# A change to a kernel

A Trainium2 kernel in raw Bass. Each change is traced through the code before it is run; then its result is given, and at the end why.

## The inputs

From the reference program:

~~~python
D_MODEL = 2048
BATCH = 1
SEQ = 256
DEPTH = 1
DN_HEADS = 16
DN_DK = 128
DN_DV = 128
DN_CONV = 4
DN_CHUNK = 64
DN_QK = DN_HEADS * DN_DK
DN_V = DN_HEADS * DN_DV
DA_HEADS = 16
DA_HEAD_DIM = 64
DA_V_DIM = 2 * DA_HEAD_DIM
DA_QK = DA_HEADS * 2 * DA_HEAD_DIM
DA_V = DA_HEADS * DA_V_DIM
Q_BLOCK = 128
D_FF = -(-8 * D_MODEL // (3 * 256)) * 256
DEEPNORM_ALPHA = (2 * DEPTH) ** 0.25
DEEPNORM_BETA = (8 * DEPTH) ** -0.25
LN_EPS = 1e-5
RMS_EPS = 1e-6
IN_SIZES = (DN_QK, DN_QK, DN_V, DN_V, DN_HEADS, DN_HEADS, DA_QK, DA_QK, DA_V, D_MODEL, D_MODEL)
D_IN = sum(IN_SIZES)
kernel_name = 'hybrid_gdn_diffattn_alibi_deepnorm'
_drawn_inputs = setup_inputs
def setup_inputs(seed: int = 0) -> dict:
    key = jax.random.key(seed)
    ks = jax.random.split(key, 16)
    f32 = jnp.float32
    bounds = _partition_bounds()
    def dense(k, shape, fan_in, gain=1.0):
        return jax.random.normal(k, shape, f32) * (gain * fan_in ** -0.5)
    col_scale = np.ones((D_IN,), np.float32)
    col_scale[bounds[2]:bounds[3]] = DEEPNORM_BETA
    col_scale[bounds[8]:bounds[9]] = DEEPNORM_BETA
    x = jax.random.normal(ks[0], (BATCH, SEQ, D_MODEL), f32)
    w_in = dense(ks[1], (DEPTH, D_MODEL, D_IN), D_MODEL) * jnp.asarray(col_scale)
    conv_w = dense(ks[2], (DEPTH, DN_CONV, 2 * DN_QK + DN_V), DN_CONV)
    a_log = jnp.log(jax.random.uniform(ks[3], (DEPTH, DN_HEADS), f32, 1.0, 16.0))
    dt = jnp.exp(jax.random.uniform(ks[4], (DEPTH, DN_HEADS), f32, math.log(1e-3), math.log(1e-1)))
    dt_bias = dt + jnp.log(-jnp.expm1(-dt))
    dn_norm_w = 1.0 + 0.02 * jax.random.normal(ks[5], (DEPTH, DN_DV), f32)
    da_lambda = 0.1 * jax.random.normal(ks[6], (DEPTH, 4, DA_HEAD_DIM), f32)
    da_norm_w = 1.0 + 0.02 * jax.random.normal(ks[7], (DEPTH, DA_V_DIM), f32)
    w_branch_a = dense(ks[8], (DEPTH, DN_V, D_MODEL), DN_V, DEEPNORM_BETA)
    w_branch_b = dense(ks[9], (DEPTH, DA_V, D_MODEL), DA_V, DEEPNORM_BETA)
    w_out = dense(ks[10], (DEPTH, D_MODEL, D_MODEL), D_MODEL, DEEPNORM_BETA)
    ln_g = 1.0 + 0.02 * jax.random.normal(ks[11], (DEPTH, 2, D_MODEL), f32)
    ln_b = 0.02 * jax.random.normal(ks[12], (DEPTH, 2, D_MODEL), f32)
    w_gate = dense(ks[13], (DEPTH, D_MODEL, D_FF), D_MODEL, DEEPNORM_BETA)
    w_up = dense(ks[14], (DEPTH, D_MODEL, D_FF), D_MODEL, DEEPNORM_BETA)
    w_down = dense(ks[15], (DEPTH, D_FF, D_MODEL), D_FF, DEEPNORM_BETA)
    return {'x': x, 'w_in': w_in, 'conv_w': conv_w, 'a_log': a_log, 'dt_bias': dt_bias,
            'dn_norm_w': dn_norm_w, 'da_lambda': da_lambda, 'da_norm_w': da_norm_w,
            'w_branch_a': w_branch_a, 'w_branch_b': w_branch_b, 'w_out': w_out,
            'ln_g': ln_g, 'ln_b': ln_b, 'w_gate': w_gate, 'w_up': w_up, 'w_down': w_down}
def setup_inputs(seed=0):
    import zlib
    import numpy as np
    out = dict(_drawn_inputs(seed))
    spreads = {}
    factors = {'a_log': 3.048, 'dn_norm_w': 8.0, 'da_lambda': 3.354, 'da_norm_w': 8.0}
    for name, (base, spread) in spreads.items():
        noise = np.random.default_rng([zlib.crc32(name.encode()), seed]).standard_normal(out[name].shape)
        drawn = base * np.exp(spread * noise) if base else spread * noise
        out[name] = __import__('jax').numpy.asarray(drawn.astype(out[name].dtype))
    for name, factor in factors.items():
        out[name] = (out[name] * factor).astype(out[name].dtype)
    return out
~~~

## The kernel

This version passes the check below. Parts that the changes do not touch are left out, as marked.

~~~python
import math
from contextlib import ExitStack
import numpy as np
import concourse.bass as bass
from concourse import mybir
F32 = mybir.dt.float32
I32 = mybir.dt.int32
F32R = mybir.dt.float32r
ALU = mybir.AluOpType
ACT = mybir.ActivationFunctionType
X = mybir.AxisListType.X
P = 128
D = 2048
SEQ = 256
TOK = SEQ // P
KC = D // P
HEADS = 16
HB = 4
NB = HEADS // HB
CH = 64
SB = 32
CONV = 4
D_FF = -(-8 * D // (3 * 256)) * 256
NG = 512
TK = 2
CONV_SLOTS = [(8, 10), (16, 18), (24, 26)]
DA_TURN = [{19: 5, 20: 2, 21: 5, 22: 4}, {25: 3, 26: 4, 28: 4, 29: 3, 30: 2}]
DA_TURN_FIRST = [{s: 2 for s in range(8, 16)}, {s: 2 for s in range(16, 24)}]
HEAD_SLOTS = [0, 6, 12, 18]
PV_SLOTS = [5, 11, 17, 23]
OH_SLOTS = [9, 15, 21, 27]
OT2_SLOTS = [10, 16, 22, 28]
CONV_LINKS, BUILD_LINKS, SCAN_LINKS, DA_LINKS = 12, 14, 7, 25
OT_SLOTS = (12, 14)
TURN = range(1, 7)
TURN_HI = 8
GAIN = (11, 13)
XP = [(0, 2), (2, 4), (4, 8), (8, 12), (12, 16)]
HALVED = 2
ROWS = range(2, 6)
WARM = 2
LATE_LO = 4
ROUNDS = 5
TPG = KC // TK
RING = 4
AHEAD = 3
ALPHA = 2.0 ** 0.25
LAMBDA_INIT = 0.8 - 0.6 * math.exp(0.0)
LN_EPS = 1e-5
RMS_EPS = 1e-6
FG = D_FF // NG
PIECES = [(0, 4), (4, 8), (8, FG)]
BODY = 4 * TPG
N_DN, N_DA = 0, NB * BODY
N_GB = N_DA + NB * BODY
N_BR = N_GB + BODY
N_OUT = N_BR + 2 * BODY
N_FFN = N_OUT + BODY
N_TILES = N_FFN + 2 * TPG * FG + 4 * (D_FF // P // TK)
LEVELS = 6
CONST = {}
_at = 0
for _n, _w in [("ident", P), ("after", P), ("same", P), ("upto", CH), ("eye", CH), ("incl", CH),
               ("pairs", CH), ("level", LEVELS * CH), ("negdist", 3 * P), ("slopes", HEADS)]:
    CONST[_n] = (_at, _at + _w)
    _at += _w
NCONST = _at
PARAM = {}
# ... lines 69 to 72 left out
NPARAM = _at
SC = {"beta": (0, 8), "eg": (8, 16), "tail": (16, 24), "g": (24, 32), "glo": (32, 40)}
NSC = 40
NCUR = 24
DS = {"e": (0, 8), "rinv": (8, 16), "rk": (16, 24), "ss": (24, 32), "qs": (32, 40), "os": (40, 48), "rs": (48, 56)}
NDS = 56
def build(nc, xT, xrow, weights, w_ab, consts, early, params, lam_in, ln_in, out):
    ctx = ExitStack()
    def sb(name, shape, dt=F32):
        return ctx.enter_context(nc.sbuf_tensor(name, shape, dt))
    def sem(name):
        return ctx.enter_context(nc.semaphore(name))
    with ctx:
# ... lines 86 to 88 left out
        def tmp(name, shape):
            return dn.enter_context(nc.sbuf_tensor(name, shape, F32))
        cT = tmp("cT", [P, 3, HB, SEQ])
        decm = tmp("decm", [P, 8, P])
        AT = tmp("AT", [P, 8, P])
        QKT = tmp("QKT", [P, 8, P])
        TTf = tmp("TTf", [P, 8, P])
        T = tmp("T", [P, 8, CH])
# ... lines 97 to 105 left out
        S = tmp("S", [P, HB, P])
        zs = tmp("zs", [P, 2, NG])
        g_hi, g_lo = (dn.enter_context(nc.sbuf_tensor(n, [P, 8, P], F32R)) for n in ("g_hi", "g_lo"))
        g_r = dn.enter_context(nc.sbuf_tensor("g_r", [P, TOK * HEADS], F32R))
# ... lines 110 to 123 left out
        sm = sb("sm", [P, 72])
# ... lines 125 to 135 left out
        vda = sb("vda", [P, TOK, NG])
        soft = sb("soft", [P, 9 * P])
        pr = soft[:, 0:6 * P].rearrange("p (m n) -> p m n", m=2)
        pT = soft[:, 6 * P:9 * P]
        ln_flat = scal[:, :, :].rearrange("p j n -> p (j n)")
        ln_rows = ln_flat[0:SB, 0:P]
        lnT = ln_flat[:, P:P + SB]
        turned = soft[:, 0:4 * SEQ].rearrange("p (c s) -> p c s", c=4)
        oh = sb("oh", [P, TOK, P])
        pg = [[ctx.enter_context(nc.psum_tensor(f"pg{a}{t}", [P, NG], F32)) for t in range(TOK)] for a in range(2)]
        B = [ctx.enter_context(nc.psum_tensor(f"B{i}", [P, NG], F32)) for i in range(4)]
        def c(name):
            a, b = CONST[name]
            return cst[:, a:b]
        def s_(name):
            a, b = SC[name]
            return cur[:, a:b]
        ident = c("ident")
        B4 = [b[:, :].rearrange("p (h d) -> p h d", h=HB) for b in B]
        B8 = [b[:, :].rearrange("p (h d) -> p h d", h=8) for b in B]
        C8 = [b[:, 0:8 * SB].rearrange("p (h d) -> p h d", h=8) for b in B]
        def conv_bank(kind, half):
            return B[1 if kind == 0 and half else 0]
        def bc(ap, n):
            return ap.unsqueeze(2).broadcast_to([P, ap.shape[1], n])
        def rep(ap, m):
            return ap.unsqueeze(1).broadcast_to([P, m, ap.shape[1]])
        def d_(name):
            a, b = DS[name]
            return dsm[:, a:b]
        def by_body(ap):
            return ap.rearrange("p (j h) -> p j h", h=HB)
        def flat(ap):
            return ap.rearrange("p a b -> p (a b)")
        def units(buf):
            return buf[:, :, :, :].rearrange("p t h d -> p (t h) d")
        xt4 = [cT[:, 0], cT[:, 1], cT[:, 2], flat(units(vn)).rearrange("p (h s) -> p h s", h=HB)]
        xres = [b[:, :, :].rearrange("p h s -> p (h s)").rearrange("p (t n) -> p t n", t=TOK) for b in (qT, kT)]
        w_first = flat(AT[:, :, :])[:, 0:NG].rearrange("p (k c) -> p k c", c=2 * HEADS)
        w_ab2 = act_a[:, 0, 0:4, :].rearrange("p a b -> p (a b)").rearrange("p (k c) -> p k c", c=4 * HEADS)
        warm = flat(TTf[:, :, :])
        def xt(a, b):
            return xt4[a // 4][:, a % 4:a % 4 + b - a, :]
        xf = [b[:, t, :].rearrange("p (q s) -> p q s", q=4) for b in (hraw, vda) for t in range(TOK)]
        vr8, vn8, od8 = units(vr), units(vn), units(od)
        zs8 = zs[:, :, :].rearrange("p t n -> p (t n)").rearrange("p (i d) -> p i d", d=P)
        def ring(r):
            return whi[:, r], wlo[:, r]
        def stay(i):
            return [flat(act_b[:, f, 4 * i:4 * i + 4, :]).rearrange("p (k n) -> p k n", k=TK) for f in range(2)]
        def out_at(q):
            return stay(q) if q < RING else ring(q - RING)
        def ffn_at(f):
            return ring(f % RING) if f < RING or f >= TPG else stay(f - RING)
        LAST = 2 * (FG - 8)
        def end_at(s):
            return stay(s - 3 * LAST) if 3 * LAST <= s < 3 * LAST + 2 else ring(s % RING)
# ... lines 193 to 220 left out
        N = {n: sem(n) for n in once + counted}
        class Chain:
            def __init__(self, eng, sm_, base=0):
                self.eng, self.sem, self.base, self.n = eng, sm_, base, 0
            def mark(self, ins):
                self.n += 1
                ins.then_inc(self.sem, 1)
                return self.base + self.n
            def until(self, count):
                self.eng.wait_ge(self.sem, count)
            def __call__(self, ins):
                self.until(self.mark(ins))
        def hi(buf, k, n, t0=0, t1=SEQ):
            return buf[:, 0, bass.ds(k, n), t0:t1]
        def lo(buf, k, n, t0=0, t1=SEQ):
            return buf[:, 1, bass.ds(k, n), t0:t1]
        def ffn_walk(eng, up, down):
# ... lines 238 to 258 left out
        def _(sp):
            def x_in(i):
                a, b = XP[i]
                sp.dma_start(xt(a, b), xT[a // 4, :, a % 4:a % 4 + b - a, :]).then_inc(xt_full[i], 16)
            def w_in(i):
                if i < HALVED:
                    sp.dma_start(raw[:, i, 0], weights[i][:, 0:NG]).then_inc(half_full[i], 16)
                    sp.dma_start(raw[:, i, 1], weights[i][:, NG:2 * NG]).then_inc(raw_full[i], 16)
                else:
                    sp.dma_start(raw[:, i].rearrange("p k n -> p (k n)"), weights[i]).then_inc(raw_full[i], 16)
# ... lines 269 to 274 left out
            def later(m, rs=range(RING)):
                for r in rs:
                    sp.wait_ge(hi_done, RING * m + r - RING + 1)
                    sp.wait_ge(lo_done, RING * m + r - RING + 1)
                    sp.dma_start(raw[:, r].rearrange("p k n -> p (k n)"),
                                 weights[bass.ds(RING * m + r, 1)].rearrange("o p n -> (o p) n")
                                 ).then_inc(raw_full[r], 16)
# ... lines 282 to 284 left out
            sp.dma_start(par[:, :], params).then_inc(const_full, 16)
            sp.dma_start(vda[:, 0, 0:4 * CH], lam_in).then_inc(const_full, 16)
            later(1, range(2, RING))
            with sp.Fori(2, out_m) as m:
                later(m)
            sp.wait_ge(N["dve_oT2"], 1 + HEADS)
            sp.dma_start(ln_rows, ln_in[0, 0, :, :].rearrange("a (c p) -> (a c) p", p=P)).then_inc(lnT_full, 16)
            for g in range(2):
# ... lines 293 to 316 left out
        def _(pe):
            def mm(o, l, r, start=True, stop=True):
                return nc.tensor.matmul(o, l, r, start=start, stop=stop)
            def early_tile(n):
# ... lines 321 to 350 left out
            def half_tile(m, at, x, k0, pair, t, first, last):
                pe.wait_ge(hi_done, m + 1)
                pe.wait_ge(lo_done, m + 1)
                for k in range(TK):
                    xh = x[:, 0, k0 + k, t * P:(t + 1) * P]
                    xl = x[:, 1, k0 + k, t * P:(t + 1) * P]
                    mm(pg[pair][t][:, :], xh, at[0][:, k, :], first and k == 0, False)
                    mm(pg[pair][t][:, :], xh, at[1][:, k, :], False, False)
                    end = mm(pg[pair][t][:, :], xl, at[0][:, k, :], False, last and k == TK - 1)
                return end
# ... lines 361 to 387 left out
            def x_ready(s):
                need = {4: 4, 6: 5}
                if s in need:
                    pe.wait_ge(x_hi, need[s])
                    pe.wait_ge(x_lo, need[s])
            def turn_conv(j, kind, half):
# ... lines 394 to 397 left out
                if kind == 1 and half == 0:
                    pe.wait_ge(N["dve_oT"], 1 + 2 * j)
                if kind == 2 and half == 0:
                    pe.wait_ge(N["dve_v"], 1 + 2 * j + 2)
# ... lines 402 to 407 left out
            def dn_conv(j, s):
                for kind, slots in enumerate(CONV_SLOTS):
                    for half in range(2):
                        if s == (slots[0] if kind == 0 else slots[half]):
                            turn_conv(j, kind, half)
            def waits_end():
                pe.sem_inc(N["pe_passed"], 1)
            def sub(q):
                return slice(q * SB, (q + 1) * SB)
            def dn_build(j, s):
# ... lines 418 to 491 left out
                if s == 28:
                    pe.wait_ge(N["act_silu"], 1 + 3 * j + 3)
                    for t in range(TOK):
                        for h in range(HB):
                            last = mm(B4[3 * t][:, h, :], cT[:, 0, h, t * P:(t + 1) * P], cT[:, 2, h, t * P:(t + 1) * P])
                        last.then_inc(N["pe_kq"], 1)
            def dn_scan(j, s, alone=False):
                if s == 0:
                    pe.wait_ge(N["act_x21"], 1 + j + 1)
# ... lines 501 to 513 left out
                if s == 2:
                    pe.wait_ge(N["act_s"], 1 + j + 1)
                    for h in range(HB):
                        mm(B4[1][:, h, :], cT[:, 0, h, P:SEQ], S[:, h, :])
                        last = mm(B4[0][:, h, :], cT[:, 2, h, P:SEQ], S[:, h, :])
                    last.then_inc(N["pe_ks"], 1)
                if s == 3:
# ... lines 521 to 524 left out
                if s == 4:
# ... lines 526 to 529 left out
                    last.then_inc(N["pe_o1"], 1)
                    for t in range(TOK):
                        for h in range(HB):
                            last = nc.tensor.transpose(B4[t][:, h, :], cT[:, 2, h, t * P:(t + 1) * P], ident)
                    last.then_inc(N["pe_qtok"], 1)
                if s in OT_SLOTS:
                    t = OT_SLOTS.index(s)
                    pe.wait_ge(N["dve_oh"], 1 + 2 * j + t + 1)
                    if not alone:
                        pe.wait_ge(N["dve_conv"], 1 + 6 * (j + 1) + 2)
                        pe.wait_ge(N["dve_oT"], 1 + 2 * j + t)
                    for h in range(HB):
                        last = nc.tensor.transpose(B4[2 + t if alone else 0][:, h, :], od[:, t, h, :], ident)
                    last.then_inc(N["pe_oT"], 1)
            def da_mix(j, s):
                for h, s0 in enumerate(HEAD_SLOTS):
                    if s == PV_SLOTS[h]:
                        pe.wait_ge(N["act_pT"], 1 + HB * j + h + 1)
                        mm(B[3][:, 0:P], pT[:, 0:P], vda[:, 0, h * P:(h + 1) * P])
                        mm(B[3][:, P:2 * P], pT[:, P:2 * P], vda[:, 0, h * P:(h + 1) * P], True, False)
                        mm(B[3][:, P:2 * P], pT[:, 2 * P:3 * P], vda[:, 1, h * P:(h + 1) * P], False, True
                           ).then_inc(N["pe_pv"], 1)
                for h, s0 in enumerate(HEAD_SLOTS):
                    if s == s0:
                        pe.wait_ge(N["dve_qkT"], 1 + 2 * j + 2)
                        pe.wait_ge(N["dve_s1"], 1 + HB * j + h)
                        pe.wait_ge(N["dve_oT"], 1 + 2 * NB)
                        for t in range(TOK):
                            for m in range(2):
                                a = slice(m * CH, (m + 1) * CH)
                                last = mm(B[1 + m][:, t * P:t * P + (t + 1) * P],
                                          qT[a, h, t * P:(t + 1) * P], kT[a, h, 0:(t + 1) * P])
                        last.then_inc(N["pe_s"], 1)
                    if s == s0 + 4:
                        pe.wait_ge(N["dve_pd"], 1 + HB * j + h + 1)
                        pe.wait_ge(N["dve_oh2"], 1 + HB * j + h)
                        pe.wait_ge(N["dve_oT"], 1 + 2 * NB)
                        for i in range(3):
                            last = nc.tensor.transpose(B[3][:, i * P:(i + 1) * P], pr[:, 0, i * P:(i + 1) * P], ident)
                        last.then_inc(N["pe_pT"], 1)
                for h in range(HB):
                    if s == OT2_SLOTS[h]:
                        pe.wait_ge(N["dve_oh2"], 1 + HB * j + h + 1)
                        pe.wait_ge(N["dve_oT2"], 1 + HB * j + h)
                        pe.wait_ge(N["dve_oT"], 1 + 2 * NB)
                        for t in range(TOK):
                            last = nc.tensor.transpose(B[0][:, t * P:(t + 1) * P], oh[:, t, :], ident)
                        last.then_inc(N["pe_oT2"], 1)
            def turn_rows(cnt, n):
                pe.wait_ge(N["dve_m"], 1 + cnt + 1)
                pe.wait_ge(N["dve_mT"], 1 + cnt)
                for t in range(TOK):
                    for i in range(4):
                        last = nc.tensor.transpose(B4[t][:, i, :], hraw[:, t, i * P:(i + 1) * P], ident)
                last.then_inc(N["pe_mT"], 1)
            def body(n, g, a, mixes=(), before=None):
                for i in range(4):
                    pair = i % 2
                    pe.wait_ge(evac[pair], g + i // 2)
                    for q in range(TPG):
                        s = i * TPG + q
                        if before:
                            before(s)
                        gemm_tile(n + s, s, a, TK * q, pair, q == TPG - 1)
                        for mix in mixes:
                            mix(s)
# ... lines 596 to 599 left out
            with pe.Fori(1, NB) as j:
                body(j * BODY, 2 * j, act_x, [lambda s: dn_scan(j - 1, s), lambda s: dn_conv(j, s),
                                              lambda s: dn_build(j, s)])
            body(N_DA, 2 * NB, act_x, [lambda s: dn_scan(NB - 1, s, True)])
            with pe.Fori(1, NB) as j:
                body(N_DA + j * BODY, 2 * NB + 2 * j, act_x, [lambda s: da_mix(j - 1, s)])
            body(N_GB, 4 * NB, act_x, [lambda s: da_mix(NB - 1, s)])
            def first_up(n, g):
                pe.wait_ge(evac[0], g)
                for t in range(TOK):
                    for f in range(TPG):
# ... lines 611 to 617 left out
                        if t == 1:
                            end.then_inc(tile_used, 1)
            def pair_of_groups(n, g, regs, x1=False):
                if x1:
                    first_up(n, g)
                for i in range(1 if x1 else 0, 2):
                    pe.wait_ge(evac[i], g)
                    for q in range(TPG):
                        gemm_tile(n + i * TPG + q, q, regs[i], TK * q, i, q == TPG - 1)
            pe.wait_ge(N["dve_oT2"], 1 + HEADS)
            g0 = 4 * NB + 2
            pair_of_groups(N_BR, g0, (act_a, act_b))
            with pe.Fori(1, NB) as j:
                pair_of_groups(N_BR + 2 * TPG * j, g0 + j, (act_a, act_b))
            def merged_ready(s):
                if s in (0, TPG - 2):
                    pe.wait_ge(N["dve_mT"], 1 + NB - (s == 0))
            def turn_x1(t, cq):
                i = 4 * t + cq
                pe.wait_ge(N["act_xn"], i + 1)
                if i >= 4:
                    pe.wait_ge(N["act_x1f"], i - 3)
                for q in range(4):
                    last = nc.tensor.transpose(B4[i % 4][:, q, :],
                                               y[:, t, (4 * cq + q) * P:(4 * cq + q + 1) * P], ident)
                last.then_inc(N["pe_x1T"], 1)
# ... lines 644 to 662 left out
            def up(n, g, cnt, place, cq=None):
                pair_of_groups(n, g, (act_a, act_a), isinstance(n, int) and n == N_FFN)
# ... lines 665 to 686 left out
        def _(act):
            def copy(o, i, scale=1.0):
                return nc.scalar.activation(o, i, ACT.Copy, scale=scale)
            def split(n, s):
                if isinstance(n, int) and n + s + AHEAD >= N_TILES:
                    return
                rounds, r = divmod(s + AHEAD, RING)
                act.wait_ge(raw_full[r], (16 // RING) * n + 16 * (rounds + 1))
                act.wait_ge(tile_used, n + s)
                copy(whi[:, r], raw[:, r]).then_inc(hi_done, 1)
            def split_to(m, used, at):
                act.wait_ge(raw_full[m % RING], 16 * (m // RING + 1))
                act.wait_ge(tile_used, used)
                copy(at[0], raw[:, m % RING]).then_inc(hi_done, 1)
            def x_in(i):
                a, b = XP[i]
                act.wait_ge(xt_full[i], 16)
                copy(act_x[:, 0, a:b, :], xt(a, b)).then_inc(x_hi, 1)
            def w_in(i):
                if i < HALVED:
                    act.wait_ge(half_full[i], 16)
                    copy(whi[:, i, 0], raw[:, i, 0]).then_inc(first_hi, 1)
                    act.wait_ge(raw_full[i], 16)
                    copy(whi[:, i, 1], raw[:, i, 1]).then_inc(hi_done, 1)
                else:
                    act.wait_ge(raw_full[i], 16)
                    copy(whi[:, i], raw[:, i]).then_inc(hi_done, 1)
            for i in range(AHEAD):
                x_in(i)
                w_in(i)
            x_in(3)
            def prologue(s):
                if s == 0:
                    x_in(4)
                    act.wait_ge(ab_full, 16)
                    copy(w_ab2[:, :, 0:2 * HEADS], w_first).then_inc(N["act_ab2"], 1)
                if s == 5:
                    act.wait_ge(N["pe_ab"], 1)
# ... lines 725 to 748 left out
            def rows_out(pair, dst, func=ACT.Copy, scale=1.0):
                for t in range(TOK):
                    last = nc.scalar.activation(dst(t), pg[pair][t][:, :], func, scale=scale)
                last.then_inc(evac[pair], 1)
            def dn_evac(n, i, j):
                act.wait_ge(tile_used, n)
                if i < 3:
                    act.wait_ge(N["pe_conv"], 1 + 6 * j + 2 * i)
                    rows_out(i % 2, lambda t: hraw[:, t, :])
                else:
                    act.wait_ge(N["dve_oh"], 1 + 2 * j)
                    rows_out(1, lambda t: zs[:, t, :], ACT.Silu)
# ... lines 761 to 776 left out
            def dn_build(j, s):
# ... lines 778 to 808 left out
                if s == 27:
# ... lines 810 to 813 left out
                    copy(Pm[CH:P, 0:HB, :], B8[1][CH:P, 0:HB, :])
                    copy(Pm[0:CH, HB:8, :], B8[1][0:CH, HB:8, :]).then_inc(N["act_p21"], 1)
                if s == 28:
                    act.wait_ge(N["pe_x21"], 1 + j + 1)
                    copy(TTf[0:CH, 0:HB, CH:P], B8[2][0:CH, 0:HB, :], -1.0)
                    copy(TTf[0:CH, HB:8, CH:P], B8[1][0:CH, 0:HB, :], -1.0).then_inc(N["act_x21"], 1)
            def dn_scan(j, s, alone=False):
                if s == 1:
                    act.wait_ge(N["pe_so"], 1 + 2 * j + 1)
                    copy(S[:, :, :], B4[2]).then_inc(N["act_s"], 1)
                    act.wait_ge(N["pe_so"], 1 + 2 * j + 2)
                    copy(od[:, 0], B4[3]).then_inc(N["act_o0"], 1)
                if s == 5:
                    act.wait_ge(N["dve_o1"], 1 + j + 1)
# ... lines 828 to 832 left out
                if s - 1 in OT_SLOTS:
                    t = OT_SLOTS.index(s - 1)
                    act.wait_ge(N["pe_oT"], 1 + 2 * j + t + 1)
                    copy(hi(act_a, HB * j, HB, t * P, (t + 1) * P), B4[2 + t if alone else 0]).then_inc(N["act_oT"], 1)
            def body(n, evac_fn, mixes=()):
                for s in range(BODY):
                    split(n, s)
                    for mix in mixes:
                        mix(s)
                    if s % TPG == TPG - 1:
                        evac_fn(n + s + 1, s // TPG)
# ... lines 844 to 847 left out
            def da_evac(n, i, j, first):
# ... lines 849 to 857 left out
                if what == "v":
                    act.wait_ge(N["pe_pv"], 1 + HB * j)
                    rows_out(i % 2, lambda t: vda[:, t, :])
                if what == "g":
                    act.wait_ge(N["dve_oT"], 1 + 2 * NB)
                    rows_out(i % 2, lambda t: gates[:, 0, t, bass.ds(NG * j, NG)])
            def da_mix(j, s):
                for h, s0 in enumerate(HEAD_SLOTS):
                    if s == s0 + 1:
                        act.wait_ge(N["dve_mx"], 1 + HB * j + h + 1)
                        for r, (a, b) in enumerate([(0, P), (P, 3 * P)]):
                            for m in range(2):
                                i = 2 * r + m
                                last = nc.scalar.activation(pr[:, m, a:b], pr[:, m, a:b], ACT.Exp,
                                                            bias=sm[:, 28 + i:29 + i], accum_out=sm[:, 32 + i:33 + i])
                        last.then_inc(N["act_exp"], 1)
                for h, s0 in enumerate(HEAD_SLOTS):
                    if s == PV_SLOTS[h]:
                        act.wait_ge(N["pe_pv"], 1 + HB * j + h + 1)
                        for t in range(TOK):
                            last = nc.scalar.activation(pr[:, 1, t * P:(t + 1) * P], B[3][:, t * P:(t + 1) * P],
                                                        ACT.Square, accum_out=sm[:, 40 + t:41 + t])
                        last.then_inc(N["act_oss"], 1)
                    if s == s0 + 4:
                        act.wait_ge(N["pe_pT"], 1 + HB * j + h + 1)
                        act.wait_ge(N["pe_pv"], 1 + HB * j + h)
                        copy(pT[:, :], B[3][:, 0:3 * P]).then_inc(N["act_pT"], 1)
                    if s == OT2_SLOTS[h]:
                        act.wait_ge(N["pe_oT2"], 1 + HB * j + h + 1)
                        copy(hi(act_b, HB * j + h, 1), B[0][:, 0:SEQ].unsqueeze(1)).then_inc(N["act_oT2"], 1)
            body(N_DA, lambda n, i: da_evac(n, i, 0, True),
                 [lambda s: dn_scan(NB - 1, s, True)])
            with act.Fori(1, NB) as j:
                body(N_DA + BODY * j, lambda n, i: da_evac(n, i, j, False),
                     [lambda s: da_mix(j - 1, s)])
            def gb_evac(n, i):
                act.wait_ge(tile_used, n)
                rows_out(i % 2, lambda t: gates[:, 1, t, NG * i:NG * i + NG], ACT.Copy if i < 2 else ACT.Sigmoid)
            def gates_late(s):
                if 24 <= s < 30:
                    a, i = divmod(s - 24, 4)
                    if s == 24:
                        act.wait_ge(evac[0], 4 * NB + 2)
                        act.wait_ge(evac[1], 4 * NB + 1)
                    g = gates[:, a, :, NG * i:NG * i + NG]
                    nc.scalar.activation(g, g, ACT.Sigmoid).then_inc(N["act_sig"], 1)
            body(N_GB, gb_evac, [lambda s: da_mix(NB - 1, s), gates_late])
            def turn_rows(n, place):
                buf, k = place
                act.wait_ge(N["pe_mT"], 1 + n + 1)
                for t in range(TOK):
                    copy(hi(buf, k, 4, t * P, (t + 1) * P), B4[t]).then_inc(N["act_mT"], 1)
            def split_turned(n, place):
                act.wait_ge(N["dve_turn"], 1 + n + 1)
                copy(hi(*place, 4), turned).then_inc(N["act_mT"], 2)
            def pair_of_groups(n, after):
                for s in range(2 * TPG):
                    split(n, s)
                    if s == TURN_HI and after:
                        after()
# ... lines 918 to 920 left out
            def normalize(i, t, cq):
                act.wait_ge(N["act_var"], TOK * i + t + 1)
                yv = y[:, t, cq * NG:(cq + 1) * NG]
                nc.scalar.activation(yv, yv, ACT.Identity, bias=sm[:, 60 + t:61 + t], scale=sm[:, 58 + t:59 + t]
                                     ).then_inc(N["act_xn"], 1)
            def gain_x1(t, cq):
                i = 4 * t + cq
                act.wait_ge(N["pe_x1T"], i + 1)
                if i == 0:
                    act.wait_ge(N["dve_lnT"], 1)
                if i >= 4:
                    act.wait_ge(N["dve_x1T"], i - 3)
                for q in range(4):
                    k = 4 * cq + q
                    last = nc.scalar.activation(xf[i % 4][:, q, :], B4[i % 4][:, q, :], ACT.Identity,
                                                bias=lnT[:, KC + k:KC + k + 1], scale=lnT[:, k:k + 1])
                last.then_inc(N["act_x1f"], 1)
            def round_x1(t, cq):
                i = 4 * t + cq
                act.wait_ge(N["act_x1f"], i + 1)
                copy(act_a[:, 0, 4 * cq:4 * cq + 4, t * P:(t + 1) * P], xf[i % 4]).then_inc(N["act_x1T"], 1)
            def split_ffn(f):
                split_to(N_FFN + f, N_FFN + f - TPG + 1, ffn_at(f))
# ... lines 944 to 992 left out
            def down(piece, n, g, tiles, buf, cnt, place):
                for s in range(4 * tiles):
                    if piece < 2:
                        split(n, s)
                    elif s + AHEAD < 4 * tiles:
                        split_to(n + s + AHEAD, n + min(s, 3 * tiles), end_at(s + AHEAD))
                    if piece < 2 and s == TURN_HI:
                        split_turned(cnt - 2, place)
                    if piece == 2 and s == 1:
                        turn_rows(1, place)
                    if piece == 2 and s == 3 * tiles:
                        nc.scalar.activation(sm[:, 66:67], sm[:, 56:57], ACT.Sqrt)
            ffn_walk(act, up, down)
            for t in range(TOK):
                act.wait_ge(N["dve_var"], t + 1)
                nc.scalar.activation(sm[:, 58 + t:59 + t], sm[:, 56 + t:57 + t], ACT.Sqrt).then_inc(N["act_root"], 1)
        @block.gpsimd
        def _(pool):
            G = nc.gpsimd
# ... lines 1012 to 1014 left out
            def root(o, x):
                a = half[:, 0:x.shape[1]]
                for i in range(3):
                    ch(G.tensor_tensor(a, o, o, ALU.mult))
                    ch(G.tensor_tensor(a, a, x, ALU.mult))
                    ch(G.tensor_scalar(a, a, -0.5, 1.5, ALU.mult, ALU.add))
                    last = G.tensor_tensor(o, a, o, ALU.mult)
                    if i < 2:
                        ch(last)
                return last
# ... lines 1025 to 1032 left out
            for i in range(HEADS):
                pool.wait_ge(N["dve_os"], 1 + i + 1)
                root(sm[:, 48:50], sm[:, 42:44]).then_inc(N["pool_os"], 1)
        @block.vector
        def _(dve):
            V = nc.vector
            def tt(o, a, b, op):
                return V.tensor_tensor(o, a, b, op)
            def ts(o, a, s1, op0, s2=None, op1=None):
                if op1 is None:
                    return V.tensor_scalar(o, a, s1, None, op0)
                return V.tensor_scalar(o, a, s1, s2, op0, op1)
            def stt(o, a, s, b, op0, op1):
                return V.scalar_tensor_tensor(out=o, in0=a, scalar=s, in1=b, op0=op0, op1=op1)
            def seed(o, x):
                return ts(o.bitcast(I32), x.bitcast(I32), -0.5, ALU.mult, float(0x5F3759DF), ALU.add)
            def split(n, s):
                if isinstance(n, int) and n + s + AHEAD >= N_TILES:
                    return
                r = (s + AHEAD) % RING
                dve.wait_ge(hi_done, n + s + AHEAD + 1)
                dve.wait_ge(tile_used, n + s)
                tt(wlo[:, r], raw[:, r], whi[:, r], ALU.subtract).then_inc(lo_done, 1)
            def split_to(m, used, at):
                dve.wait_ge(hi_done, m + 1)
                dve.wait_ge(tile_used, used)
                tt(at[1], raw[:, m % RING], at[0], ALU.subtract).then_inc(lo_done, 1)
# ... lines 1060 to 1063 left out
            def x_in(i):
                a, b = XP[i]
                dve.wait_ge(x_hi, i + 1)
                tt(act_x[:, 1, a:b, :], xt(a, b), act_x[:, 0, a:b, :], ALU.subtract).then_inc(x_lo, 1)
            def w_in(i):
                if i < HALVED:
                    dve.wait_ge(first_hi, i + 1)
                    tt(wlo[:, i, 0], raw[:, i, 0], whi[:, i, 0], ALU.subtract).then_inc(first_lo, 1)
                    dve.wait_ge(hi_done, i + 1)
                    tt(wlo[:, i, 1], raw[:, i, 1], whi[:, i, 1], ALU.subtract).then_inc(lo_done, 1)
                else:
                    dve.wait_ge(hi_done, i + 1)
                    tt(wlo[:, i], raw[:, i], whi[:, i], ALU.subtract).then_inc(lo_done, 1)
# ... lines 1077 to 1080 left out
            def prologue(s):
# ... lines 1082 to 1102 left out
                    V.tensor_copy(after_r[:, :], c("after"))
# ... lines 1104 to 1107 left out
                if s == 5:
                    dve.wait_ge(const_full, 48)
                    dve.wait_ge(N["pe_abT"], 1)
                    for t in range(TOK):
                        pro(tt(pz[:, 0, t * HEADS:(t + 1) * HEADS], B[1][:, 32 * t + HEADS:32 * t + 2 * HEADS], par[:, slice(*PARAM["dt"])],
                               ALU.add))
                    stt(pz[:, 1, :], pz[:, 0, :], -1.0, pz[:, 0, :], ALU.mult, ALU.max).then_inc(N["dve_sc0"], 1)
                    dve.wait_ge(N["act_pro"], 1)
                    e, r, r2 = pz[:, 1, :], pz[:, 2, :], g_all[:, :]
# ... lines 1117 to 1142 left out
                if s == 7:
                    dve.wait_ge(N["dve_g"], 2)
                    tt(g_hi[:, :, :], rep(c("same"), 8), bc(gcur[:, 0:8], P), ALU.mult)
                    tt(g_lo[:, :, :], rep(c("same"), 8), bc(gcur[:, 8:16], P), ALU.mult).then_inc(N["rows"], 1)
                if s == 12:
                    dve.wait_ge(N["act_tot"], 1)
            def g_next(j):
                dve.wait_ge(N["rows"], 1 + j)
                V.tensor_copy(gcur[:, :].unsqueeze(1), scal[:, bass.ds(j, 1), NCUR:NSC]).then_inc(N["dve_g"], 1)
# ... lines 1152 to 1174 left out
            def dn_build(j, s, ch):
# ... lines 1176 to 1179 left out
                if s == 13:
                    dve.wait_ge(N["act_sqk"], 1 + j + 1)
                    tt(ktail[:, :, :], B4[3], bc(s_("tail")[:, 0:HB], P), ALU.mult).then_inc(N["dve_ktail"], 1)
                    ch(V.tensor_reduce(d_("ss"), QKT[:, :, :], X, ALU.add))
                    ch(ts(d_("ss"), d_("ss"), RMS_EPS, ALU.add))
# ... lines 1185 to 1224 left out
                if s in (20, 22):
                    t = (s - 20) // 2
                    dve.wait_ge(N["pe_v"], 1 + 2 * j + t + 1)
                    if t == 0:
                        dve.wait_ge(N["pool_rinv"], 1 + j + 1)
                    tt(vr[:, t], B4[0], bc(d_("rinv")[:, HB * t:HB * (t + 1)], P), ALU.mult).then_inc(N["dve_v"], 1)
                if s in (28, 29):
                    t = s - 28
                    dve.wait_ge(N["pe_kq"], 1 + 2 * j + t + 1)
                    tt(QKT[:, 4 * t:4 * t + 4, :], B4[3 * t], decm[:, 4 * t:4 * t + 4, :], ALU.mult
                       ).then_inc(N["dve_qk"], 1)
            def dn_scan(j, s, ch, alone=False):
                if s in (0, 3):
                    t = s // 3
                    dve.wait_ge(N["pe_z"], 1 + 2 * j + t + 1)
                    tt(vn[:, t], B4[1 + t], bc(d_("e")[:, HB * t:HB * (t + 1)], P), ALU.mult).then_inc(N["dve_vn"], 1)
                if s == 2:
                    dve.wait_ge(N["pe_ks"], 1 + j + 1)
# ... lines 1243 to 1267 left out
                if s - 1 in OT_SLOTS:
                    t = OT_SLOTS.index(s - 1)
                    dve.wait_ge(N["act_oT"], 1 + 2 * j + t + 1)
                    tt(lo(act_a, HB * j, HB, t * P, (t + 1) * P), B4[2 + t if alone else 0],
                       hi(act_a, HB * j, HB, t * P, (t + 1) * P), ALU.subtract).then_inc(N["dve_oT"], 1)
            def body(n, mixes=()):
                for s in range(BODY):
                    split(n, s)
                    for mix in mixes:
                        mix(s)
            def chained(name, base, fn, j, links, slots=BODY, **more):
                ch = Chain(dve, N[name], 1 + base)
                def run(s):
                    fn(j, s, ch, **more)
                    if s == slots - 1:
                        assert ch.n == links, (name, ch.n)
                return run
# ... lines 1285 to 1289 left out
            def da_mix(j, s, ch):
# ... lines 1291 to 1294 left out
                for h, s0 in enumerate(HEAD_SLOTS):
                    if s == s0:
                        dve.wait_ge(N["pe_s"], 1 + HB * j + h + 1)
                        dve.wait_ge(N["act_oss"], 1 + HB * j + h)
                        for m in range(2):
                            ins = stt(pr[:, m, :], c("negdist"), sm[:, 44 + h:45 + h], B[1 + m][:, 0:3 * P],
                                      ALU.mult, ALU.add)
                        ins.then_inc(N["dve_s1"], 1)
                        dve.wait_ge(N["dve_s1"], 1 + HB * j + h + 1)
                        V.tensor_reduce(sm[:, 24:26], pr[:, :, 0:P], X, ALU.max)
                        ch(V.tensor_reduce(sm[:, 26:28], pr[:, :, P:3 * P], X, ALU.max))
                        ts(sm[:, 28:32], sm[:, 24:28], -1.0, ALU.mult).then_inc(N["dve_mx"], 1)
                    if s == s0 + 2:
                        dve.wait_ge(N["act_exp"], 1 + HB * j + h + 1)
                        ch(V.reciprocal(sm[:, 36:40], sm[:, 32:36]))
                        ch(ts(sm[:, 37:40:2], sm[:, 37:40:2], lam[:, 0:1], ALU.mult))
                        for r, (a, b) in enumerate([(0, P), (P, 3 * P)]):
                            ins = ts(pr[:, 1, a:b], pr[:, 1, a:b], sm[:, 37 + 2 * r:38 + 2 * r], ALU.mult)
                        ch(ins)
                        for r, (a, b) in enumerate([(0, P), (P, 3 * P)]):
                            ins = stt(pr[:, 0, a:b], pr[:, 0, a:b], sm[:, 36 + 2 * r:37 + 2 * r], pr[:, 1, a:b],
                                      ALU.mult, ALU.subtract)
                        ins.then_inc(N["dve_pd"], 1)
                for h in range(HB):
                    if s == PV_SLOTS[h]:
                        dve.wait_ge(N["act_oss"], 1 + HB * j + h + 1)
                        ch(ts(sm[:, 42:44], sm[:, 40:42], 1.0 / P, ALU.mult, RMS_EPS, ALU.add))
                        seed(sm[:, 48:50], sm[:, 42:44]).then_inc(N["dve_os"], 1)
                    if s == OH_SLOTS[h]:
                        dve.wait_ge(N["pool_os"], 1 + HB * j + h + 1)
                        dve.wait_ge(N["pe_oT2"], 1 + HB * j + h)
                        ch(tt(oh[:, :, :], B[3][:, 0:SEQ].rearrange("p (t d) -> p t d", t=TOK), bc(sm[:, 48:50], P),
                              ALU.mult))
                        stt(oh[:, :, :], oh[:, :, :], 1.0 - LAMBDA_INIT, rep(par[:, slice(*PARAM["daw"])], TOK),
                            ALU.mult, ALU.mult).then_inc(N["dve_oh2"], 1)
                    if s == OT2_SLOTS[h]:
                        dve.wait_ge(N["act_oT2"], 1 + HB * j + h + 1)
                        tt(lo(act_b, HB * j + h, 1), B[0][:, 0:SEQ].unsqueeze(1), hi(act_b, HB * j + h, 1), ALU.subtract
                           ).then_inc(N["dve_oT2"], 1)
            blocks_in = hraw[:, :, :].rearrange("p t (c b x) -> p t c b x", c=4, x=SB)
            def blocks_out(dst):
                return dst.rearrange("p c (t a x) -> p t c a x", t=TOK, x=SB)
            def da_turns(j, s, first):
                for which, slots in enumerate(DA_TURN_FIRST if first else DA_TURN):
                    if s not in slots:
                        continue
                    at = sum(n for k, n in slots.items() if k < s)
                    if at == 0:
                        g = which if first else which + 1
                        dve.wait_ge(evac[g % 2], 2 * NB + 2 * j + g // 2 + 1)
# ... lines 1345 to 1351 left out
            body(N_DA, [chained("scan_chain", SCAN_LINKS * (NB - 1), dn_scan, NB - 1, SCAN_LINKS,
                                alone=True), lambda s: da_turns(0, s, True)])
            with dve.Fori(1, NB) as j:
                body(N_DA + BODY * j, [chained("da_chain", DA_LINKS * (j - 1), da_mix, j - 1, DA_LINKS),
                                       lambda s: da_turns(j, s, False)])
            body(N_GB, [chained("da_chain", DA_LINKS * (NB - 1), da_mix, NB - 1, DA_LINKS)])
            def turn_rows(cnt, place):
                buf, k = place
                for t in range(TOK):
                    dve.wait_ge(N["act_mT"], 1 + 2 * cnt + t + 1)
                    ins = tt(lo(buf, k, 4, t * P, (t + 1) * P), B4[t], hi(buf, k, 4, t * P, (t + 1) * P), ALU.subtract)
                ins.then_inc(N["dve_mT"], 1)
# ... lines 1364 to 1378 left out
            def branch(n, j, turn):
                for s in range(2 * TPG):
# ... lines 1381 to 1390 left out
                    if s == 2 * TPG - 1:
# ... lines 1392 to 1395 left out
                        dve.wait_ge(evac[1], 4 * NB + 2 + j + 1)
                        tt(hraw[:, :, :], hraw[:, :, :], vda[:, :, :], ALU.add).then_inc(N["dve_m"], 1)
            dve.wait_ge(N["act_sig"], 6)
            branch(N_BR, 0, False)
# ... lines 1400 to 1429 left out
            def mean_var(t):
                lnc(V.bn_aggr(lnmv[:, t, :], lnst[:, t, :, :].rearrange("p g s -> p (g s)")))
                lnc(ts(sm[:, 56 + t:57 + t], lnmv[:, t, 1:2], LN_EPS, ALU.add))
                lnc(seed(sm[:, 58 + t:59 + t], sm[:, 56 + t:57 + t]))
            def newton(t):
                a, o, x = sm[:, 64:65], sm[:, 58 + t:59 + t], sm[:, 56 + t:57 + t]
                lnc(stt(a, o, -0.5, o, ALU.mult, ALU.mult))
                lnc(tt(a, a, x, ALU.mult))
                lnc(stt(o, a, 1.5, o, ALU.add, ALU.mult))
            def shift(t):
                stt(sm[:, 60 + t:61 + t], lnmv[:, t, 0:1], -1.0, sm[:, 58 + t:59 + t], ALU.mult, ALU.mult
                    ).then_inc(N["act_var"], 1)
            def finish(t):
                def centre(cq):
                    a = slice(cq * NG, (cq + 1) * NG)
                    return lnc.mark(stt(y[:, t, a], y[:, t, a], lnmv[:, t, 0:1], lnp[:, 0, a], ALU.subtract, ALU.mult))
# ... lines 1446 to 1464 left out
            def split_x1(t, cq):
                i = 4 * t + cq
                dve.wait_ge(N["act_x1T"], i + 1)
                tt(act_a[:, 1, 4 * cq:4 * cq + 4, t * P:(t + 1) * P], xf[i % 4],
                   act_a[:, 0, 4 * cq:4 * cq + 4, t * P:(t + 1) * P], ALU.subtract).then_inc(N["dve_x1T"], 1)
            def split_ffn(f):
                split_to(N_FFN + f, N_FFN + f - TPG + 1, ffn_at(f))
            def last_group(t):
                yv = y[:, t, 3 * NG:4 * NG]
                ins = stt(yv, xres[1][:, t, :], ALPHA, pg[1][t][:, :], ALU.mult, ALU.add)
                if t == 1:
                    ins.then_inc(evac[1], 1)
                    dve.wait_ge(evac[1], 4 * NB + 2 + NB + 2)
                else:
                    lnc(ins)
                lnc(V.bn_stats(lnst[:, t, 3, :], yv))
                mean_var(t)
# ... lines 1482 to 1577 left out
            def down(piece, n, g, tiles, buf, cnt, place):
                if piece == 2:
                    down_last(n, g, tiles, cnt, place)
                else:
                    for i in range(2):
                        down_half(piece, n, g, i, tiles, cnt, place)
# ... lines 1584 to 1590 left out
    def put(name, a):
        out[:, slice(*CONST[name])] = a
# ... lines 1593 to 1612 left out
def _tiles(w):
    k, n = w.shape
    return w.reshape(k // (TK * P), TK, P, n // NG, NG).transpose(3, 0, 2, 1, 4).reshape(n // NG, k // (TK * P), P, TK * NG)
def kernel(**inputs):
# ... lines 1617 to 1636 left out
    def ups(f0, f1):
        for f in range(f0, f1):
            stream.append(wg[f])
            stream.append(wu[f])
    def down(p):
        f0, f1 = PIECES[p]
        for g in range(4):
            stream.append(wd[g][2 * f0:2 * f1])
# ... lines 1645 to 1652 left out
    def wide(v):
        return np.broadcast_to(v.reshape(1, -1), (P, v.size))
# ... lines 1655 to 1667 left out
    for name, v in data.items():
        arrays["in_" + name] = np.ascontiguousarray(v)
        aps.append(nc.dram_tensor("in_" + name, v.shape, mybir.dt.from_np(v.dtype), kind="ExternalInput").ap())
    aps.append(nc.dram_tensor("out", (1, SEQ, D), F32, kind="ExternalOutput").ap())
# ... lines 1672 to 1675 left out
~~~

## The check

Each version is built for the chip and then run in the instruction-level simulator with its race detector on. The run must end, and the outputs must be finite and agree with the reference within bounds. A version can fail by a data race, a semaphore race, a deadlock, NaN or inf, wrong values, a read of memory that it has not written, or a refusal by the build. The simulator fills memory that was never written with NaN and refuses most reads of bytes that still belong to an earlier tile.

## Change 1, to the kernel above

~~~diff
--- before.py
+++ after.py
@@ -29,7 +29,7 @@
 HEAD_SLOTS = [0, 6, 12, 18]
 PV_SLOTS = [5, 11, 17, 23]
 OH_SLOTS = [9, 15, 21, 27]
-OT2_SLOTS = [10, 16, 22, 28]
+OT2_SLOTS = [11, 17, 23, 29]
 CONV_LINKS, BUILD_LINKS, SCAN_LINKS, DA_LINKS = 12, 14, 7, 25
 OT_SLOTS = (12, 14)
 TURN = range(1, 7)
@@ -545,6 +545,8 @@
                 for h, s0 in enumerate(HEAD_SLOTS):
                     if s == PV_SLOTS[h]:
                         pe.wait_ge(N["act_pT"], 1 + HB * j + h + 1)
+                        pe.wait_ge(N["dve_oh2"], 1 + HB * j + h)
+                        pe.wait_ge(N["dve_oT"], 1 + 2 * NB)
                         mm(B[3][:, 0:P], pT[:, 0:P], vda[:, 0, h * P:(h + 1) * P])
                         mm(B[3][:, P:2 * P], pT[:, P:2 * P], vda[:, 0, h * P:(h + 1) * P], True, False)
                         mm(B[3][:, P:2 * P], pT[:, 2 * P:3 * P], vda[:, 1, h * P:(h + 1) * P], False, True
@@ -562,15 +564,16 @@
                         last.then_inc(N["pe_s"], 1)
                     if s == s0 + 4:
                         pe.wait_ge(N["dve_pd"], 1 + HB * j + h + 1)
-                        pe.wait_ge(N["dve_oh2"], 1 + HB * j + h)
+                        pe.wait_ge(N["dve_oT2"], 1 + HB * j + max(h - 1, 0))
                         pe.wait_ge(N["dve_oT"], 1 + 2 * NB)
                         for i in range(3):
-                            last = nc.tensor.transpose(B[3][:, i * P:(i + 1) * P], pr[:, 0, i * P:(i + 1) * P], ident)
+                            last = nc.tensor.transpose(B[0][:, i * P:(i + 1) * P], pr[:, 0, i * P:(i + 1) * P], ident)
                         last.then_inc(N["pe_pT"], 1)
                 for h in range(HB):
                     if s == OT2_SLOTS[h]:
                         pe.wait_ge(N["dve_oh2"], 1 + HB * j + h + 1)
                         pe.wait_ge(N["dve_oT2"], 1 + HB * j + h)
+                        pe.wait_ge(N["act_pT"], 1 + HB * j + min(h + 2, HB))
                         pe.wait_ge(N["dve_oT"], 1 + 2 * NB)
                         for t in range(TOK):
                             last = nc.tensor.transpose(B[0][:, t * P:(t + 1) * P], oh[:, t, :], ident)
@@ -881,7 +884,7 @@
                     if s == s0 + 4:
                         act.wait_ge(N["pe_pT"], 1 + HB * j + h + 1)
                         act.wait_ge(N["pe_pv"], 1 + HB * j + h)
-                        copy(pT[:, :], B[3][:, 0:3 * P]).then_inc(N["act_pT"], 1)
+                        copy(pT[:, :], B[0][:, 0:3 * P]).then_inc(N["act_pT"], 1)
                     if s == OT2_SLOTS[h]:
                         act.wait_ge(N["pe_oT2"], 1 + HB * j + h + 1)
                         copy(hi(act_b, HB * j + h, 1), B[0][:, 0:SEQ].unsqueeze(1)).then_inc(N["act_oT2"], 1)
~~~

### Trace

1. Hunks in order.
   - `OT2_SLOTS` becomes [11, 17, 23, 29], on PE, ACT and DVE.
   - PE PV block: adds waits on `dve_oh2` and `dve_oT` before writing B[3].
   - PE `s0 + 4` block: the `dve_oh2` wait becomes `dve_oT2 >= 1 + HB*j + max(h-1, 0)`; the three transposes write B[0][:, 0:384].
   - PE OT2 block: adds `act_pT >= 1 + HB*j + min(h+2, HB)`; B[0][:, 0:256] is still its target.
   - ACT: `copy(pT[:, :], B[0][:, 0:3 * P])`.

2. PE order for B[0] in one trip. Slots: 4 P0, 10 P1, 11 O0, 16 P2, 17 O1, 22 P3, 23 O2, 29 O3 (P = probability transposes, O = output transposes). At 11, 17 and 23 the PV loop runs ahead of the OT2 loop.

3. Does P(h) overwrite an O that is still being read? With base = 1+4j, the P waits on `dve_oT2` are base+0, +0, +1, +2. P2 needs O0 read, and gets count +1; P3 needs O1, and gets +2. P1 has no O of this trip before it. P0 with j=1 needs O3 of trip 0, whose increment brings `dve_oT2` to 1+4 = 5; the wait is 5. The DVE subtraction itself follows `act_oT2`, so both readers of B[0] are covered.

4. Does P1 overwrite P0 before ACT has copied it? PE passed `pe.wait_ge(N["act_pT"], 1 + HB * j + h + 1)` at slot 5 for h=0. Does O(h) overwrite the latest P? O0 follows P1 and waits base+2; O1 follows P2 and waits +3; O2 follows P3 and waits +4; O3 waits min(5,4) = +4, also P3. Each value names exactly the last P written. O(h) after O(h-1) keeps `dve_oT2 >= base+h`.

5. B[3] now holds only PV output. PV(h) needs the Square and the `oh` product of h-1 finished. `dve_oh2 >= base+h` stands in front, and that increment follows `pool_os`, `dve_os` and `act_oss` of the same head. For j=1, h=0 the value is 5, head 3 of trip 0. The dropped `dve_oh2` wait at P protected B[3], which P no longer touches.

6. First use after the scan: `dn_scan(NB - 1, s, True)` puts its output transposes in B4[2] and B4[3], read by ACT then DVE, ending in `dve_oT` = 1+2·NB. PV and P both wait for 9. B[0]'s earlier scan contents (`pe_ks`, `pe_qtok`) are consumed before the `oh` chain that leads to `pe_oT` and `dve_oT`; part of that is left out, but DVE is a strict FIFO, and P0 also waits for `dve_pd`, issued later on it.

7. Bank conflict between ACT and DVE in B[0]? The Trainium skill's PSUM page makes even two concurrent reads of one bank a collision. DVE reads O(h) after `act_oT2`. ACT's next B[0] read is the copy of P(h+2) (or the next trip's P0), behind `pe_pT`, behind `dve_oT2 >= base+h+1`. For h=0: P2 waits base+1, exactly O0 read. For O2 the next is P0 of the following trip, which waits for all four. In B[3], ACT's Square for h+1 follows `pe_pv`, behind `dve_oh2` of h. Both banks stay exclusive.

8. Deadlock at shared slot 11? PE: PV1 waits `act_pT` base+2 (ACT slot 10) and `dve_oh2` base+1 (DVE slot 9); then O0, whose waits are the same two plus old ones. ACT slot 11 runs h=0 first: waits `pe_oT2` base+1, then h=1: `pe_pv` base+2. PE has no wait for ACT's slot-11 work, so it gets through. DVE slot 11: `act_oT2` base+1, then `act_oss` base+2, in ACT's order. Slot 9's DVE `oh` waits `pe_oT2` base+0. P1 at slot 10 needs only `dve_pd` from DVE slot 8. Slots 17 and 23 repeat this; at 23, O2 wants base+4 from ACT slot 22.

9. Slot 29: O3 needs `dve_oh2` base+4 from DVE slot 27; ACT and DVE follow in slot 29. Their `split` calls run ahead of the mixes, and tile 29 for PE was split at slot 26. BODY is 32, so all slots execute. DVE slot 15 waits `pe_oT2` base+1, given at PE slot 11, before `oh` is rewritten.

10. `DA_LINKS`: head chain calls are 1+3+1+1 = 6, times 4 = 24, and the other comes from left-out lines; none sits in the OT2 branch, so 25 is unaffected. Bytes: 384 fp32 = 1536 in a 2048-byte bank. `ident` and `pr` are unchanged operands; PV groups open and close alone in B[3].

11. Exit: PE waits `dve_oT2 >= 1 + HEADS` before the branches, so O3 of the last trip is read before `turn_rows` writes B4[0]. B[3]'s last reads precede that increment on DVE.

12. No fault is found. The riskiest new access is O(h) writing B[0] behind P(h+1); the wait `min(h + 2, HB)` on `act_pT` closes it, and the `max(h-1, 0)` wait closes the opposite direction. The forecast is a pass.

Verdict before the run: it passes the check (chance of passing: 93 in 100).

### Result

The version passed the check. It also gave the right result on a Trainium2 chip.

## Why change 1 passed

A near version failed with a data race:

~~~text
PsumBankConflict: PSUM bank conflict (core 0): DVE READ(B0) and the earlier Activation READ(B0) both use PSUM bank 4, partitions 0-31, and nothing orders them: the earlier instruction is Activation instruction #446 and engine DVE is only synchronized with Activation instructions through #444.
Prior Instruction I-8986 : ACT Activation out=[dt.float32@soft_set+512:[[1152, 128], [1, 128]], dt.float32@sm_set+41:[[72, 128], [1, 1]]] in=[dt.float32@B0_set+384:[[512, 128], [1, 128]], 0, 1, 0] func=ActivationFunctionType.Square  update:S[act_oss]++1
[cut]
~~~

From that version to this one (the hunks that bear on the fault; one other is left out):

~~~diff
--- before.py
+++ after.py
@@ -166,5 +166,4 @@
         def by_body(ap):
             return ap.rearrange("p (j h) -> p j h", h=HB)
-        pv = B4[0][:, TOK:2 * TOK, :]
         def flat(ap):
             return ap.rearrange("p a b -> p (a b)")
@@ -549,7 +548,7 @@
                         pe.wait_ge(N["dve_oh2"], 1 + HB * j + h)
                         pe.wait_ge(N["dve_oT"], 1 + 2 * NB)
-                        mm(pv[:, 0, :], pT[:, 0:P], vda[:, 0, h * P:(h + 1) * P])
-                        mm(pv[:, 1, :], pT[:, P:2 * P], vda[:, 0, h * P:(h + 1) * P], True, False)
-                        mm(pv[:, 1, :], pT[:, 2 * P:3 * P], vda[:, 1, h * P:(h + 1) * P], False, True
+                        mm(B[3][:, 0:P], pT[:, 0:P], vda[:, 0, h * P:(h + 1) * P])
+                        mm(B[3][:, P:2 * P], pT[:, P:2 * P], vda[:, 0, h * P:(h + 1) * P], True, False)
+                        mm(B[3][:, P:2 * P], pT[:, 2 * P:3 * P], vda[:, 1, h * P:(h + 1) * P], False, True
                            ).then_inc(N["pe_pv"], 1)
                 for h, s0 in enumerate(HEAD_SLOTS):
@@ -566,8 +565,8 @@
                     if s == s0 + 4:
                         pe.wait_ge(N["dve_pd"], 1 + HB * j + h + 1)
-                        pe.wait_ge(N["act_pT"], 1 + HB * j + h)
+                        pe.wait_ge(N["dve_oT2"], 1 + HB * j + max(h - 1, 0))
                         pe.wait_ge(N["dve_oT"], 1 + 2 * NB)
                         for i in range(3):
-                            last = nc.tensor.transpose(B[3][:, i * P:(i + 1) * P], pr[:, 0, i * P:(i + 1) * P], ident)
+                            last = nc.tensor.transpose(B[0][:, i * P:(i + 1) * P], pr[:, 0, i * P:(i + 1) * P], ident)
                         last.then_inc(N["pe_pT"], 1)
                 for h in range(HB):
@@ -575,4 +574,5 @@
                         pe.wait_ge(N["dve_oh2"], 1 + HB * j + h + 1)
                         pe.wait_ge(N["dve_oT2"], 1 + HB * j + h)
+                        pe.wait_ge(N["act_pT"], 1 + HB * j + min(h + 2, HB))
                         pe.wait_ge(N["dve_oT"], 1 + 2 * NB)
                         for t in range(TOK):
@@ -879,5 +879,5 @@
                         act.wait_ge(N["pe_pv"], 1 + HB * j + h + 1)
                         for t in range(TOK):
-                            last = nc.scalar.activation(pr[:, 1, t * P:(t + 1) * P], pv[:, t, :],
+                            last = nc.scalar.activation(pr[:, 1, t * P:(t + 1) * P], B[3][:, t * P:(t + 1) * P],
                                                         ACT.Square, accum_out=sm[:, 40 + t:41 + t])
                         last.then_inc(N["act_oss"], 1)
@@ -1327,5 +1327,5 @@
                         dve.wait_ge(N["pool_os"], 1 + HB * j + h + 1)
                         dve.wait_ge(N["pe_oT2"], 1 + HB * j + h)
-                        ch(tt(oh[:, :, :], pv, bc(sm[:, 48:50], P),
+                        ch(tt(oh[:, :, :], B[3][:, 0:SEQ].rearrange("p (t d) -> p t d", t=TOK), bc(sm[:, 48:50], P),
                               ALU.mult))
                         stt(oh[:, :, :], oh[:, :, :], 1.0 - LAMBDA_INIT, rep(par[:, slice(*PARAM["daw"])], TOK),
~~~

The easiest place to break is slot 11, now both `OT2_SLOTS[0]` and `PV_SLOTS[1]`. ACT there issues the copy of O0 out of B[0], then two Squares on PV1. DVE waits only for `act_oT2` before its own B[0] read in `tt(lo(act_b, HB * j + h, 1), B[0][:, 0:SEQ]...`, so Squares and subtraction may overlap.

Here the Squares read `B[3][:, t * P:(t + 1) * P]`, so the overlap uses two banks. In the near version `pv = B4[0][:, TOK:2 * TOK, :]` put PV in B[0] columns 256 to 511. The message shows a Square at `B0_set+384`, #446, with DVE synchronized only through #444, likely the O copy. Disjoint columns do not help. The message and the skill's PSUM page both count two reads in one bank and quadrant as a conflict.

B[0] is now shared by P and O. `act_pT >= 1 + HB * j + min(h + 2, HB)` holds O(h) until the last P is copied. `dve_oT2 >= 1 + HB * j + max(h - 1, 0)` holds each P until the last O is subtracted. In B[3], DVE's product follows `act_oss`, and the next PV follows `dve_oh2`.

The trace in hindsight. The forecast was right. Step 7 decided it, with steps 3 to 5: they close both banks by the real waits.

Step 7 is false in "For O2 the next is P0 of the following trip": ACT's next B[0] read is the copy of O3 at slot 29, held behind PE's `dve_oT2` wait of base+3. The conclusion survives.

Step 8 is false in "P1 at slot 10 needs only `dve_pd`": it also waits for `dve_oT2` base+0 and `dve_oT` of 9, both met earlier.

Step 6 rested partly on left-out scan lines. The pass settles that handover and the absence of a deadlock in the simulator; the chip run separately gave the right result.

To carry over. When a change moves a PSUM reader into a slot shared with another stage, list every ACT and DVE read of that bank, disjoint columns included, and check that each pair across the two engines is ordered, directly or through another engine.
